# A change to a kernel

A Trainium2 kernel in raw Bass. Each change is traced through the code before it is run; then its result is given, and at the end why.

## The inputs

From the reference program:

~~~python
D_MODEL = 1024
BATCH = 1
SEQ = 128
DEPTH = 1
DEC_BATCH = 1
DEC_SEQ = 512
PAST_LEN = 128
GRID_W = 64
EPS = 1e-6
D_A = D_MODEL // 4
NH_A = 4
HD_A = D_A // NH_A
CHUNK = 128
D_B = D_MODEL // 2
HD_B = 64
NH_B = D_B // HD_B
NA_WIN_R = 8
NA_WIN_C = 16
ATTN_SCALE = HD_B ** -0.5
D_C = D_MODEL - D_A - D_B
SSM_CH = 16
SSM_G = D_C // SSM_CH
SSM_P = 64
DT_MIN = 0.001
DT_MAX = 0.1
D_IN = 2 * D_A + 3 * D_B + D_C
IN_SPLITS = (2 * D_A, 2 * D_A + D_B, 2 * D_A + 2 * D_B, 2 * D_A + 3 * D_B)
N_EXPERTS = 64
TOP_K = 8
N_EXP_GROUPS = 8
TOPK_GROUPS = 4
D_EXPERT = 256
D_SHARED = 256
ROUTE_SCALE = 2.5
MOE_BLOCK = 128
kernel_name = 'hybrid_prefix_diffusion_step'
~~~

The reference program's inputs, by name, type and shape:

~~~text
x_prompt: float32 [1, 128, 1024]
x_sample: float32 [1, 512, 1024]
cache_k: float32 [1, 1, 128, 8, 64]
cache_v: float32 [1, 1, 128, 8, 64]
state_ssm_re: float32 [1, 1, 2, 16, 64]
state_ssm_im: float32 [1, 1, 2, 16, 64]
c: float32 [1, 1024]
c_ctx: float32 [1024]
g_pre_mix: float32 [1, 1024]
g_post_mix: float32 [1, 1024]
g_pre_ffn: float32 [1, 1024]
g_post_ffn: float32 [1, 1024]
w_ada: float32 [1, 1024, 6144]
b_ada: float32 [1, 6144]
w_in: float32 [1, 1024, 2304]
w_out: float32 [1, 1024, 1024]
sgu_g: float32 [1, 256]
w_sp: float32 [1, 4, 128, 128]
b_sp: float32 [1, 4, 128]
rpb: float32 [1, 8, 15, 31]
ssm_a_re: float32 [1, 2, 16, 64]
ssm_a_im: float32 [1, 2, 16, 64]
ssm_log_dt: float32 [1, 2, 16]
ssm_b_re: float32 [1, 2, 16, 64, 16]
ssm_b_im: float32 [1, 2, 16, 64, 16]
ssm_c_re: float32 [1, 2, 16, 16, 64]
ssm_c_im: float32 [1, 2, 16, 16, 64]
ssm_d: float32 [1, 256]
w_glu: float32 [1, 256, 256]
b_glu: float32 [1, 256]
w_router: float32 [1, 1024, 64]
b_router: float32 [1, 64]
w_e_gate: float32 [1, 64, 1024, 256]
w_e_up: float32 [1, 64, 1024, 256]
w_e_down: float32 [1, 64, 256, 1024]
w_s_gate: float32 [1, 1024, 256]
w_s_up: float32 [1, 1024, 256]
w_s_down: float32 [1, 256, 1024]
~~~

## The kernel

This version passes the check below. Parts that the changes do not touch are left out, as marked.

~~~python
from contextlib import ExitStack
import numpy as np
import concourse.bass as bass
from concourse import mybir
F32 = mybir.dt.float32
BF16 = mybir.dt.bfloat16
I32 = mybir.dt.int32
ALU = mybir.AluOpType
ACT = mybir.ActivationFunctionType
AX = mybir.AxisListType
P = 128
D = 1024
KD = D // P
LAT, CTX = 512, 128
TOK = LAT + CTX
NT = TOK // P
CTX_T = NT - 1
D_A, D_B, D_C = 256, 512, 256
D_IN = 2 * D_A + 3 * D_B + D_C
# ... lines 20 to 23 left out
QC = P // GR
# ... lines 25 to 30 left out
G, NS, CH = 16, 64, 16
# ... lines 32 to 34 left out
NC = CL + CC
SL = CL + 1 + CC + 1
NR = SL - 1
# ... lines 38 to 53 left out
MASKED = -30000.0
TWO_PI = 2 * np.pi
PI_HI = 6.28125
PI_MID = 0.00193500518798828125
PI_LO = float(TWO_PI - PI_HI - PI_MID)
ROUND = 1.5 * 2.0 ** 23
class Shared:
    pass
class Chain:
    def __init__(self, sem):
        self.sem, self.n = sem, 0
    def on(self, eng):
        self.eng = eng
        return self
    def __call__(self, ins):
        self.n += 1
        ins.then_inc(self.sem, 1)
        self.eng.wait_ge(self.sem, self.n)
def project(nc, k, a):
    bank, ring, hT, ident = k.bank, k.ring, k.hT, k.ident
    scope = ExitStack()
    sem = k.scoped_sem(scope)
    sb = k.scoped(scope)
    X = k.mixed_flat.rearrange("p (t n) -> p t n", t=NT)
    cT = sb("cT", [P, 2, KD])
    cS = sb("cS", [P, KD, 32])
    sel4 = sb("sel4", [P, 2])
    pt = [sb(f"part{i}", [P, 512]) for i in range(2)]
    bT, gT = sb("bT", [P, 2, KD]), sb("gT", [P, KD])
    modT = sb("modT", [P, 2, KD, 2])
    modrow, brow, grow = (sb(n, [2, 2, 512]) for n in ("modrow", "brow", "grow"))
# ... lines 85 to 92 stand in the diff
    dd, m1, m2 = (sb(n, [P, KC])[:, :] for n in ("dd", "m1", "m2"))
    stats, mv = sb("stats", [P, NT, 6]), sb("mv", [P, NT, 2])
    grms, grstd = (sb(n, [P, NT])[:, :] for n in ("grms", "grstd"))
    bsp_in, iotas, var_ready, grms_ready, vn_ready = sem("bsp_in"), sem("iotas"), sem("var_ready"), sem("grms_ready"), sem("vn_ready")
    wsp_t, wsp_taken, gate_ready = sem("wsp_t"), sem("wsp_taken"), sem("gate_ready")
    rpbT = sb("rpbT", [NH * 15, BW + QC])
    rpb_in, skew_out = k.soft["rpb_in"], k.soft["skew_out"]
    aa = sb("aa", [GD, 2, P])
    h0s = sb("h0s", [GD, P])
    ldt = sb("ldt", [P, GD])
    BA, BB = sb("BA", [P, GD, CH]), sb("BB", [P, GD, CH])
    C1, C2 = sb("C1", [P, GD, CH]), sb("C2", [P, GD, CH])
    Dg = sb("Dg", [CH, G, CH])
    dB = sb("dB", [CH, D_C])
    pr, pim = sb("pr", [P, Q + 1, GD]), sb("pim", [P, Q + 1, GD])
    xpr, xpi = sb("xpr", [P, Q, GD]), sb("xpi", [P, Q, GD])
    wpr, wpi = sb("wpr", [P, Q, GD]), sb("wpi", [P, Q, GD])
    sm = [sb(f"sm{i}", [P, GD]) for i in range(14)]
    A, B = k.ring[3], k.mixed_flat[:, 0:GD * P]
    junk = A[:, 2048:2048 + D]
    cc = [A[:, i * 512:(i + 1) * 512].rearrange("p (q n) -> p q n", q=4) for i in range(2)]
    B1, B2 = (A[:, i * 512:(i + 1) * 512].rearrange("p (g c) -> p g c", c=CH) for i in (2, 3))
    bre_im, bim_re = (z[0:GD, :, :].rearrange("p j n -> p (j n)")[:, 0:2 * NS * CH] for z in (k.qT, k.kT))
    cm = [k.mixed_flat[:, GD * P + i * P:GD * P + (i + 1) * P] for i in range(4)]
    kF, kB = (k.mixed_flat[:, i * 256:(i + 1) * 256].rearrange("p (g c) -> p g c", c=CH) for i in (18, 19))
    c_in, x_in, bT_in = sem("c_in"), [sem(f"x_in{t}") for t in range(NT)], sem("bT_in")
    w_sem = [sem(f"w_in{i}") for i in range(5)]
    cs_zero, cs_ready = sem("cs_zero"), sem("cs_ready")
    acc_ready, acc_taken = sem("acc_ready"), sem("acc_taken")
    row_in, mod_stored = [k.soft[f"row_in{i}"] for i in range(2)], [k.soft[f"mod_stored{i}"] for i in range(2)]
    sq_done, rms_done, xn_ready = sem("sq_done"), sem("rms_done"), sem("xn_ready")
# ... lines 124 to 150 left out
    jobs += [("v", t) for t in range(NT)] + [("pc", t) for t in range(NT)]
    at = {job: n for n, job in enumerate(jobs)}
    NB = 3
    last_of = {("in", 0): ("pa", NT - 1), ("in", 1): ("q", (3, 1)), ("in", 2): ("k", (3, 1)),
               ("in", 3): ("v", NT - 1), ("in", 4): ("pc", NT - 1)}
    before = {what: [w for w, z in loads if z == slot and use_of[w] == use_of[what] - 1] for what, slot in loads}
# ... lines 157 to 162 left out
    def _(sp):
        for v, c in enumerate((a["c_ctx"].rearrange("(p k) -> p k", k=KD), a["c"][0].rearrange("(p k) -> p k", k=KD))):
            sp.dma_start(cT[:, v, :], c).then_inc(c_in, 16)
        def load(*what):
# ... lines 167 to 170 left out
            src = (w_ada if kind == "ada" else w_in)[:, :, 512 * c:512 * c + w]
            sp.dma_start(w1(what)[:, :, 0:w], src).then_inc(w_sem[slot_of[what]], 16)
# ... lines 173 to 182 left out
        def s5_load(dst, src):
            nonlocal n_in
            n_in += 1
            sp.dma_start(dst, src).then_inc(s5_in, 16)
# ... lines 187 to 208 left out
        load("ada", 7)
        load("ada", 8)
        load("ada", 9)
        load("in", 3)
        sp.wait_ge(skew_out, 16 * QC)
        for r in range(GR):
            sp.dma_start(k.skew[r * QC:(r + 1) * QC, :, :],
                         k.skewD[:, :, GR - 1 - r:2 * GR - 1 - r, :].rearrange("c h r j -> c h (r j)")).then_inc(k.skew_in, 16)
        def store(m):
            sp.dma_start(k.matD[m], B if m == 0 else A[:, :]).then_inc(mat_out, 16)
        load("ada", 10)
        sp.wait_ge(XT_taken, GD // 4)
        store(0)
        load("ada", 11)
        sp.wait_ge(K_taken, 1)
        for s in range(Q):
            sp.dma_start(k.lagD[:, :, Q - 1 - s, :], kB[s * CH:(s + 1) * CH, :, :]).then_inc(lag_out, 16)
        for s in range(Q - 1):
            sp.dma_start(k.lagD[:, :, 2 * Q - 2 - s, :], kF[s * CH:(s + 1) * CH, :, :]).then_inc(lag_out, 16)
        for m in (1, 2):
            sp.wait_ge(mats, m)
            store(m)
        load("in", 4)
        sp.wait_ge(rot_ready, 1)
        sp.dma_start(k.rotD[0], A[:, 0:GD * SL]).then_inc(rot_out, 16)
        sp.dma_start(k.rotD[1], B[:, 0:GD * SL]).then_inc(rot_out, 16)
        sp.wait_ge(acc_ready, at[("ada", 11)] + 1)
        sp.wait_ge(v_sent[0], 48)
        sp.wait_ge(v_sent[1], 32)
        grid = k.vD.rearrange("(r c) d -> r c d", c=GW)
        for t in range(4):
# ... lines 240 to 247 stand in the diff
        sp.wait_ge(k.skew_in, 16 * GR)
    @block.gpsimd
    def _(pool):
        pl = k.pool_chain.on(pool)
        pool.memset(cS[:, :, :], 0.0).then_inc(cs_zero, 1)
        pl(pool.memset(ident[:, :], 0.0))
        pl(pool.affine_select(out=ident[:, :], in_=ident[:, :], compare_op=ALU.not_equal, fill=1.0,
                              base=0, pattern=[[-1, P]], channel_multiplier=1))
        pl(pool.memset(sel4[:, :], 0.0))
        for q in range(4):
            pl(pool.affine_select(out=sel4[:, :], in_=sel4[:, :], compare_op=ALU.not_equal, fill=1.0,
                                  base=-32 * q, pattern=[[-1, 2]], channel_multiplier=1))
        pl(pool.memset(k.flip[:, :], 0.0))
        for total in (CL - 1, 2 * (CL + 1) + CC - 1):
            w = k.flip[0:NR, 0:NR]
            pl(pool.affine_select(out=w, in_=w, compare_op=ALU.not_equal, fill=1.0,
                                  base=-total, pattern=[[1, NR]], channel_multiplier=1))
        pl(pool.memset(k.flip80[:, :], 0.0))
        for total in (CL - 1, CL + NC - 1):
            w = k.flip80[0:NC, 0:NC]
            pl(pool.affine_select(out=w, in_=w, compare_op=ALU.not_equal, fill=1.0,
                                  base=-total, pattern=[[1, NC]], channel_multiplier=1))
        pool.memset(k.eps[:, :], EPS).then_inc(k.consts, 1)
        pool.iota(lane_i[:, :], pattern=[[0, 1]], base=0, channel_multiplier=1).then_inc(iotas, 1)
        pool.iota(jj[:, :], pattern=[[1, KC]], base=0, channel_multiplier=0,
                  allow_small_or_imprecise_dtypes=True).then_inc(iotas, 1)
        pl(pool.memset(rpbT[:, :], 0.0))
        pool.dma_start(rpbT[:, SHIFT + QC - 16:SHIFT + QC + 15], a["rpb"][0].rearrange("h r c -> (h r) c")).then_inc(rpb_in, 16)
        pool.wait_ge(rpb_in, 16)
        for c in range(QC):
            pool.dma_start(k.skewD[c].rearrange("h r j -> (h r) j"),
                           rpbT[:, QC - 1 - c:QC - 1 - c + BW]).then_inc(skew_out, 16)
        def fetch(c):
            part = slice(512 * c, 512 * c + 512)
            pool.dma_start(brow[:, c % 2, :], a["b_ada"][0][part].partition_broadcast(2)).then_inc(row_in[c % 2], 16)
            if c // 2 in group_gain:
                half = slice((c % 2) * 512, (c % 2) * 512 + 512)
                pool.dma_start(grow[:, c % 2, :], group_gain[c // 2][0][half].partition_broadcast(2)).then_inc(row_in[c % 2], 16)
# ... lines 286 to 288 left out
        for c in range(4, 12):
            g, par = c // 2, c % 2
            sent[par] += 16 * (1 + (g in group_gain))
            pool.wait_ge(row_in[par], sent[par])
            pool.wait_ge(acc_taken, at[("mod", c)] + 1)
            row, b, gain = modrow[:, par, :], brow[:, par, :], grow[:, par, :]
# ... lines 295 to 299 left out
            pool.dma_start(k.modD[0:2, g, par * 512:par * 512 + 512], row).then_inc(mod_stored[par], 16)
            if c + 2 < 12:
                fetch(c + 2)
        pool.wait_ge(skew_out, 16 * QC)
        for par in range(2):
            pool.wait_ge(mod_stored[par], 64)
    @block.scalar
    def _(act):
# ... lines 308 to 328 left out
        for n, (kind, i) in enumerate(jobs):
            src = bank[n % NB]
            if (kind, i) == ("pa", 3):
                s5_functions()
            if (kind, i) == ("v", 0):
                act.wait_ge(wsp_t, 1)
                act.activation(wspT[:, :, :], bank[7][:, :].rearrange("p (h n) -> p h n", h=NH_A), ACT.Copy).then_inc(wsp_taken, 1)
            if (kind, i) == ("pc", 2):
# ... lines 337 to 339 left out
            if kind == "ada":
# ... lines 341 to 345 left out
                act.activation(pt[i % 2][:, :], src[:, :], ACT.Copy).then_inc(acc_taken, 1)
            elif kind == "mod":
                if i >= 6:
                    act.wait_ge(mod_stored[i % 2], 16 * (i // 2 - 2))
                act.activation(modrow[:, i % 2, :], src[0:2, :], ACT.Copy).then_inc(acc_taken, 1)
            elif kind == "xT":
                t, h = i
                act.activation(hT[:, 4 * h:4 * h + 4, t * P:(t + 1) * P],
                               src[:, :].rearrange("p (k n) -> p k n", k=4), ACT.Copy).then_inc(acc_taken, 1)
            elif kind == "pa":
                act.activation(k.z[:, i, :], src[:, :], ACT.Gelu_apprx_tanh).then_inc(acc_taken, 1)
            elif kind in "qk":
                j, part = i
                dst = k.qT if kind == "q" else k.kT
                tok = slice(0, LAT) if part == 0 else slice(LAT, TOK)
                dst, src = dst[:, j, tok], src[:, 0:(LAT, CTX)[part]]
                if kind == "q" and part == 0:
                    dst = dst.rearrange("p (t r c) -> p r t c", t=4, c=QC)
                    src = src.rearrange("p (r t c) -> p r t c", t=4, c=QC)
                act.activation(dst, src, ACT.Copy, scale=HD ** -0.5 if kind == "q" else 1.0).then_inc(acc_taken, 1)
            elif kind == "kctx":
                act.activation(kctx[:, :], src[:, :], ACT.Copy).then_inc(acc_taken, 1)
                act.wait_ge(acc_taken, n + 1)
                act.dma_start(k.outs["new_k"][0, 0].rearrange("s h d -> s (h d)"), kctx[:, :]).then_inc(kctx_sent, 16)
            elif kind == "v":
                if i == 1:
                    act.wait_ge(kctx_sent, 16)
                if i >= 2:
                    act.wait_ge(v_sent[i % 2], 16 * (i // 2))
                dst = vt[i % 2] if i < CTX_T else k.vctx
                act.activation(dst[:, :], src[:, :], ACT.Copy).then_inc(acc_taken, 1)
                act.wait_ge(acc_taken, n + 1)
# ... lines 378 to 388 stand in the diff
    @block.vector
    def _(dve):
        v = k.dve_chain.on(dve)
        tt, ts, stt, cp = dve.tensor_tensor, dve.tensor_scalar, dve.scalar_tensor_tensor, dve.tensor_copy
        dve.wait_ge(rms_done, 1)
        v(dve.reciprocal(rstd[:, :], rms[:, :]))
        for t in range(NT):
            ts(X[:, t, :], X[:, t, :], rstd[:, t:t + 1], None, ALU.mult).then_inc(xn_ready, 1)
        dve.wait_ge(mt_ready, 4)
        dve.wait_ge(bT_in, 32)
        both = [P, 2, KD, 2]
        v(tt(modT[:, :, :, :], bank[7][:, 0:4 * KD].rearrange("p (g k v) -> p g k v", g=2, v=2),
             bT[:, :, :].unsqueeze(3).to_broadcast(both), ALU.add))
        v(stt(modT[:, 1, :, :], modT[:, 1, :, :], 1.0, gT[:, :].unsqueeze(2).to_broadcast([P, KD, 2]), ALU.add, ALU.mult))
        dve.wait_ge(acc_taken, at[("xT", (NT - 1, 1))] + 1)
        for vec, tok in ((1, slice(0, LAT)), (0, slice(LAT, TOK))):
            for kk in range(KD):
                ts(hT[:, kk, tok], hT[:, kk, tok], modT[:, 1, kk, vec:vec + 1], modT[:, 0, kk, vec:vec + 1],
                   ALU.mult, ALU.add).then_inc(h_ready, 1)
        dt, er, ph, mag1, mag8, sn, sh, ar, ai = sm[0], sm[1], sm[2], sm[3], sm[4], sm[5], sm[6], sm[7], sm[8]
        dve.wait_ge(s5_t, 1)
        dve.wait_ge(b_t, 1)
        v(cp(ar[:, :], bank[5][:, 0:GD]))
        v(cp(ai[:, :], bank[5][:, GD:2 * GD]))
        v(cp(k.h0[:, :], bank[5][:, 2 * GD:3 * GD]))
        cp(B1, bank[3].rearrange("p (c g) -> p g c", c=CH))
        early, late = (bank[z][:, lo:lo + n * GD].rearrange("p (c g) -> p g c", g=GD) for z, lo, n in b2_at)
        ts(B2[0:NS, :, 0:B2_EARLY], early[0:NS], -1.0, None, ALU.mult)
        cp(B2[NS:P, :, 0:B2_EARLY], early[NS:P])
        ts(B2[0:NS, :, B2_EARLY:CH], late[0:NS], -1.0, None, ALU.mult)
        v(cp(B2[NS:P, :, B2_EARLY:CH], late[NS:P]))
        dve.wait_ge(dt_raw, 1)
# ... lines 421 to 430 left out
        for i, dst in enumerate((C1, C2)):
            src = bank[6 - i][:, 0:4 * P] if i == 0 else bank[4][:, 0:4 * P]
            src = src.rearrange("p (g c) -> p g c", c=CH)
            ts(dst[0:NS], src[0:NS], 1.0 if i == 0 else -1.0, None, ALU.mult)
            v(ts(dst[NS:P], src[NS:P], -1.0, None, ALU.mult))
# ... lines 436 to 453 left out
        for n in (1, 2, 4):
            b = [z[:, n:n + 1, :].to_broadcast([P, n, GD]) if n > 1 else z[:, 1:2, :] for z in (pr, pim)]
            cmul(pr[:, n + 1:2 * n + 1, :], pim[:, n + 1:2 * n + 1, :], pr[:, 1:n + 1, :], pim[:, 1:n + 1, :],
                 b[0], b[1], n * GD, lambda z: z.rearrange("p (n g) -> p n g", g=GD))
        for src, xp, wp in ((pr, xpr, wpr), (pim, xpi, wpi)):
            cp(xp[:, :, G:GD], src[:, 0:Q, G:GD])
            cp(wp[:, :, 0:G], src[:, 1:Q + 1, 0:G])
            for s in range(Q):
                cp(xp[:, s, 0:G], src[:, Q - 1 - s, 0:G])
                last = cp(wp[:, s, G:GD], src[:, Q - s, G:GD])
# ... lines 464 to 479 left out
        grb, gib = (z[:, :].unsqueeze(2).to_broadcast(full) for z in (gr, gi))
# ... lines 481 to 487 left out
        def matrix(powers_r, powers_i, m1, m2, op):
            for d in range(2):
# ... lines 490 to 493 left out
                br, bi = (z[:, :, g].unsqueeze(3).to_broadcast(shape) for z in (powers_r, powers_i))
                w1_, w2_ = (z[:, g, :].unsqueeze(1).to_broadcast(shape) for z in (m1, m2))
# ... lines 496 to 500 left out
        for g in range(G):
            last = tt(Dg[:, g, :], dB[:, g * CH:(g + 1) * CH], ident[0:CH, 0:CH], ALU.mult)
# ... lines 503 to 524 left out
        while n <= CL:
            m = min(n, CL + 1 - n)
            shape = [P, GD, m]
            br, bi = (z[:, :].unsqueeze(2).to_broadcast(shape) for z in (wr, wi))
# ... lines 529 to 542 left out
        dve.wait_ge(acc_taken, at[("pa", NT - 1)] + 1)
# ... lines 544 to 574 left out
        tt(k.z[:, :, gate], k.z[:, :, gate], k.sgu_b[:, :].unsqueeze(1).to_broadcast([P, NT, D_A]),
# ... lines 576 to 583 left out
    def _(pe):
        n_job = 0
        def begin(kind, i):
            assert jobs[n_job] == (kind, i)
            if n_job >= NB:
                pe.wait_ge(acc_taken, n_job - NB + 1)
# ... lines 590 to 605 left out
        def turned_sum(c):
            pe.wait_ge(acc_taken, at[("ada", c)] + 1)
# ... lines 608 to 612 left out
        def mod(c):
            pe.wait_ge(acc_taken, at[("ada", c)] + 1)
# ... lines 615 to 618 left out
        for t in range(NT):
            pe.wait_ge(xn_ready, t + 1)
            for h in range(2):
                out = begin("xT", (t, h))
                for kk in range(4):
                    last = pe.transpose(out[:, kk * P:(kk + 1) * P], X[:, t, 4 * h + kk:D:KD], ident[:, :])
# ... lines 625 to 633 left out
        for t in range(NT):
            if t == 2:
                pe.wait_ge(s5_in, 16 * NS5)
                for i in range(2):
                    pe.transpose(bank[5][:, i * GD:(i + 1) * GD], aa[:, i, :], ident[0:GD, 0:GD])
                pe.transpose(bank[5][:, 2 * GD:3 * GD], h0s[:, :], ident[0:GD, 0:GD]).then_inc(s5_t, 1)
                for c in range(CH):
                    pe.transpose(bank[3][:, c * GD:(c + 1) * GD], bre_im[:, c:2 * NS * CH:CH], ident[0:GD, 0:GD])
                for c in range(CH):
                    z, lo, _ = b2_at[c >= B2_EARLY]
                    col = lo + (c if c < B2_EARLY else c - B2_EARLY) * GD
                    last = pe.transpose(bank[z][:, col:col + GD], bim_re[:, c:2 * NS * CH:CH], ident[0:GD, 0:GD])
                last.then_inc(b_t, 1)
                for i, out in enumerate((bank[6], bank[4])):
                    for q in range(4):
                        last = pe.transpose(out[:, q * P:(q + 1) * P], cc[i][:, q, :], ident[:, :])
# ... lines 650 to 664 left out
        def s5_turned(part):
            if part == 0:
                pe.wait_ge(X_ready, 1)
            for n in (2 * part, 2 * part + 1):
                if n >= 2:
                    pe.wait_ge(XT_taken, n - 1)
                for g in range(4):
                    last = pe.transpose(bank[3 + n % 2][:, g * P:(g + 1) * P], A[:, (4 * n + g) * P:(4 * n + g + 1) * P],
                                        ident[:, :])
# ... lines 674 to 695 left out
        def channels(w, t):
            out = begin("pc", t)
            for kk in range(KD):
                last = pe.matmul(out[:, 0:D_C], lhsT=hT[:, kk, t * P:(t + 1) * P], rhs=w[:, kk, 0:D_C],
# ... lines 700 to 733 left out
        pe.wait_ge(acc_taken, at[("k", (3, 1))] + 1)
        for j in range(4):
            last = pe.transpose(out[:, j * P:(j + 1) * P], k.kT[:, j, LAT:TOK], ident[:, :])
        end(last)
        for h in range(NH_A):
            last = pe.transpose(bank[7][:, h * P:(h + 1) * P], k.wsp[:, h, :], ident[:, :])
        last.then_inc(wsp_t, 1)
        w = weights("in", 3)
        for t in range(NT):
            out = begin("v", t)
            for kk in range(KD):
                last = pe.matmul(out[:, :], lhsT=hT[:, kk, t * P:(t + 1) * P], rhs=w[:, kk, :],
                                 start=(kk == 0), stop=(kk == KD - 1))
            end(last)
        w = weights("in", 4)
        for t in range(NT):
            channels(w, t)
        pe.wait_ge(wsp_taken, 1)
        pe.wait_ge(vn_ready, 1)
        pe.wait_ge(K_taken, 1)
        for h in range(NH_A):
            pe.matmul(bank[3 + h][:, 0:NT * HD], lhsT=wspT[:, h, :], rhs=k.z[:, :, D_A + h * HD:D_A + (h + 1) * HD],
                      start=True, stop=True).then_inc(gate_ready, 1)
    scope.close()
    k.clear_sems()
def attend(nc, k, a):
    bank, psum, ident = k.bank, k.psum, k.ident
    scope = ExitStack()
    sem = k.scoped_sem(scope)
    sb = k.scoped(scope)
    NKEY = KEYS + P
    Vw = k.Vw
    cks, cvs = sb("cks", [P, D_B]), sb("cvs", [P, D_B])
    ckT = sb("ckT", [P, 4, P])
    skew = k.skew
    bias = [sb(f"bias{i}", [P, 2, 3, KEYS]) for i in range(2)]
# ... lines 770 to 775 stand in the diff
    s_ready, max_ready, exp_ready, prob_ready = sem("s_ready"), sem("max_ready"), sem("exp_ready"), sem("prob_ready")
    t_ready, pT_ready, o_ready, o_taken = sem("t_ready"), sem("pT_ready"), sem("o_ready"), sem("o_taken")
    units = [(hp, None) for hp in range(NH // 2)] + [(hp, t) for hp in range(NH // 2) for t in range(4)]
    NU = len(units)
    lanes = [slice(0, HD), slice(HD, P)]
    block = scope.enter_context(nc.Block())
    def keys(u):
        return P if units[u][1] is None else NKEY
    def both(u):
        return psum[:, 2 * (u % 2):2 * (u % 2) + 2, 0:keys(u)]
    def query_columns(z, t):
        return z.rearrange("p (r c) -> p r c", c=GW)[:, :, QC * t:QC * (t + 1)]
    @block.sync
    def _(sp):
        sp.dma_start(cks[:, :], a["cache_k"][0, 0].rearrange("l h d -> l (h d)")).then_inc(cache_in, 16)
        sp.dma_start(cvs[:, :], a["cache_v"][0, 0].rearrange("l h d -> l (h d)")).then_inc(cache_in, 16)
        for m in range(3):
            sp.dma_start(k.ring[MAT_RING[m]][:, :], k.matD[m]).then_inc(k.mats_in, 16)
# ... lines 794 to 799 stand in the diff
    def _(pool):
        for hp in range(NH // 2):
            if hp >= 2:
                pool.wait_ge(bias_used, 4 * (hp - 1))
            for x in range(2):
                rows = skew[:, 2 * hp + x, :].rearrange("p (r j) -> p r j", j=BW)
                for kind, off in enumerate((SHIFT, SHIFT - QC // 2, SHIFT - QC)):
                    ins = pool.tensor_tensor(bias[hp % 2][:, x, kind, :].rearrange("p (r j) -> p r j", j=KC),
                                             rows[:, :, off:off + KC],
                                             k.maskA[:, kind, :].unsqueeze(1).to_broadcast([P, GR, KC]), ALU.add)
            ins.then_inc(bias_ready, 1)
    @block.scalar
    def _(act):
        act.wait_ge(ck_t, 1)
        act.activation(ckT[:, :, :], bank[7].rearrange("p (h n) -> p h n", h=4), ACT.Copy).then_inc(ck_taken, 1)
        def exps(u):
            act.wait_ge(max_ready, u + 1)
            if u >= 2:
                act.wait_ge(t_ready, u - 1)
            for x in range(2):
                last = act.activation(prob[u % 2][:, x, 0:keys(u)], both(u)[:, x, :], ACT.Exp, bias=nmax[:, u % 2, x:x + 1],
                                      accum_out=psum_[:, u % 2, x:x + 1])
            last.then_inc(exp_ready, 1)
        def transposed(u):
            act.wait_ge(t_ready, u + 1)
            if u >= 2:
                act.wait_ge(o_ready, u - 1)
            act.activation(pT[u % 2][:, :, 0:keys(u)], psum[:, 4:6, 0:keys(u)], ACT.Copy).then_inc(pT_ready, 1)
        def gated(n):
            act.wait_ge(ya_t, n + 1)
            if n < 2:
                act.activation(k.mixedT[:, n, 0:LAT], bank[n], ACT.Copy).then_inc(ya_taken, 1)
            else:
                act.activation(k.mixedT[:, 0:2, LAT:TOK], bank[0][:, 0:2 * P].rearrange("p (c n) -> p c n", c=2),
                               ACT.Copy).then_inc(ya_taken, 1)
        exps(0)
        for u in range(NU):
            if u + 1 < NU:
                exps(u + 1)
            if u == NU - 1:
                gated(0)
                gated(1)
            transposed(u)
        gated(2)
    @block.vector
    def _(dve):
        v = k.dve_chain.on(dve)
        tt, cp = dve.tensor_tensor, dve.tensor_copy
        def top(u):
            hp, t = units[u]
            dve.wait_ge(s_ready, u + 1)
            s = both(u)
            if t is not None:
                dve.wait_ge(bias_ready, hp + 1)
                tt(s[:, :, 0:KEYS], s[:, :, 0:KEYS], bias[hp % 2][:, :, KIND[t], :], ALU.add).then_inc(bias_used, 1)
                dve.wait_ge(bias_used, 4 * hp + t + 1)
            dve.tensor_reduce(nmax[:, u % 2, :], s, axis=AX.X, op=ALU.max, negate=True).then_inc(max_ready, 1)
# ... lines 857 to 864 stand in the diff
            dst = k.mixedT[:, 2 + hp, :]
            dst = dst[:, LAT:TOK] if t is None else query_columns(dst[:, 0:LAT], t)
            src = bank[6 + u % 2][:, 0:P]
            cp(dst, src if t is None else src.rearrange("p (r c) -> p r c", c=QC)).then_inc(o_taken, 1)
        top(0)
        top(1)
        for u in range(NU):
            norm(u)
            if u + 2 < NU:
                top(u + 2)
            if u >= 2:
                out(u - 2)
        out(NU - 2)
        out(NU - 1)
    @block.tensor
    def _(pe):
        def scores(u):
            hp, t = units[u]
            if u >= 2:
                pe.wait_ge(exp_ready, u - 1)
            s = both(u)
            spans = [(0, P)] if t is None else [(0, KEYS), (KEYS, NKEY)]
            for n, (lo, hi) in enumerate(spans):
                for x, lane in enumerate(lanes):
                    q, kk = k.qT[lane, hp, :], k.kT[lane, hp, :]
                    if t is None:
                        q, kk = q[:, LAT:TOK], kk[:, LAT:TOK]
                    else:
                        q = q[:, t * P:(t + 1) * P]
                        kk = ckT[lane, hp, :] if n else \
                            kk[:, 0:LAT].rearrange("p (r c) -> p r c", c=GW)[:, :, KC0[t]:KC0[t] + KC]
                    last = pe.matmul(s[:, x, lo:hi], lhsT=q, rhs=kk, start=True, stop=True)
            last.then_inc(s_ready, 1)
        def turn(u):
            pe.wait_ge(prob_ready, u + 1)
            if u >= 1:
# ... lines 901 to 907 stand in the diff
            pe.wait_ge(pT_ready, u + 1)
            if u >= 2:
                pe.wait_ge(o_taken, u - 1)
            if t == 0 and hp == 0:
                pe.wait_ge(v_in, 16 * 16)
            vals = [k.vctx] if t is None else [Vw[:, t, 0, :], Vw[:, t, 1, :], cvs]
            for n, val in enumerate(vals):
                for x, lane in enumerate(lanes):
                    last = pe.matmul(bank[6 + u % 2][lane, 0:P], lhsT=val[:, (2 * hp + x) * HD:(2 * hp + x + 1) * HD],
                                     rhs=pT[u % 2][:, x, n * P:(n + 1) * P], start=(n == 0), stop=(n == len(vals) - 1))
            last.then_inc(o_ready, 1)
        def gated(n):
            if n < 2:
                for t in range(4):
                    last = pe.transpose(bank[n][:, t * P:(t + 1) * P], k.z[:, t, n * P:(n + 1) * P], ident[:, :])
            else:
                for c in range(2):
                    last = pe.transpose(bank[0][:, c * P:(c + 1) * P], k.z[:, CTX_T, c * P:(c + 1) * P], ident[:, :])
            last.then_inc(ya_t, 1)
        scores(0)
        scores(1)
        pe.wait_ge(cache_in, 32)
        for j in range(4):
            last = pe.transpose(bank[7][:, j * P:(j + 1) * P], cks[:, j * P:(j + 1) * P], ident[:, :])
        last.then_inc(ck_t, 1)
        pe.wait_ge(ck_taken, 1)
        for u in range(NU):
            if u + 2 < NU:
                scores(u + 2)
            if u == NU - 1:
                gated(0)
                gated(1)
# ... lines 940 to 947 left out
def scan(nc, k, a):
    bank, ident, ring = k.bank, k.ident, k.ring
    scope = ExitStack()
    sem = k.scoped_sem(scope)
    sb = k.scoped(scope)
# ... lines 953 to 959 left out
    y2 = sb("y2", [P, Q, D_C])
    yT, sg = k.hT[:, 0:2, :], k.hT[:, 2, :]
    wg = sb("wg", [P, 2, D_C])
# ... lines 963 to 1002 left out
    def _(act):
        act.wait_ge(u_zero, 1)
        for n, (z, g0, m) in enumerate(halves):
            act.wait_ge(u_t, n + 1)
            src = bank[6 + n % 2][:, 0:m * NC].rearrange("p (g c) -> p g c", c=NC)
            dst = (Uf, Ub)[z]
            act.activation(dst[:, g0:g0 + m, 1:CL + 1], src[:, :, 0:CL], ACT.Copy)
            act.activation(dst[:, g0:g0 + m, CL + 2:SL], src[:, :, CL:NC], ACT.Copy).then_inc(u_taken, 1)
        def turned_back(n):
            act.wait_ge(yT_t, n + 1)
            h, t4 = n // 2, 4 * (n % 2)
            src = bank[n % 2][:, 0:4 * NR].rearrange("p (t r) -> p t r", r=NR)
            dst = yT[:, h, :].rearrange("p (r t) -> p t r", t=Q)[:, t4:t4 + 4, :]
            act.activation(dst[:, :, 0:CL], src[:, :, 0:CL], ACT.Copy)
            act.activation(dst[:, :, CL:NC], src[:, :, CL + 1:NR], ACT.Copy).then_inc(yT_taken, 1)
        for m in range(NM):
            n = m % 4
            act.wait_ge(Y_ready, m + 1)
            if m < 4:
                act.activation(yb[0:NR, n * 512:(n + 1) * 512], bank[4 + m % 2][0:NR, :], ACT.Copy).then_inc(Y_taken, 1)
# ... lines 1023 to 1039 left out
    def _(dve):
        v = k.dve_chain.on(dve)
        tt, cp = dve.tensor_tensor, dve.tensor_copy
        dve.memset(decay[:, :, 0:1], 0.0)
        v(dve.memset(decay[:, :, CL + 1:CL + 2], 0.0))
        for lo, n in ((1, CL), (CL + 2, CC)):
            cp(decay[:, :, lo:lo + n], k.decay8[:, :].unsqueeze(2).to_broadcast([P, GD, n]))
# ... lines 1047 to 1079 left out
    def _(pe):
        def channels(n):
# ... lines 1082 to 1084 left out
            for g in range(m):
                chan = k.pc[0:NC, g0 + g, :, :].rearrange("p s c -> p (s c)")
                out = bank[6 + n % 2][:, g * NC:(g + 1) * NC]
                if z == 0:
                    last = pe.transpose(out, chan, ident[0:NC, 0:NC])
# ... lines 1090 to 1092 left out
        def inputs(m):
            i, n = m // 4, m % 4
            d, b = DIRS[i], 2 * (m % 2)
            src = (Uf, Ub)[d]
# ... lines 1097 to 1099 left out
            for g in range(4):
                gd, u = d * G + 4 * n + g, src[:, 4 * n + g, :]
# ... lines 1102 to 1126 left out
        def end_states(i):
            if i:
                pe.wait_ge(st_ready, 1)
            for j, z in enumerate((cH[i], sH[i])):
                last = pe.transpose(bank[6][0:G, j * P:(j + 1) * P], z[:, :, SL - 1], ident[:, :])
            last.then_inc(fin_t, 1)
        def turn_back(n):
# ... lines 1134 to 1136 left out
            for t in range(4):
                last = pe.transpose(bank[n % 2][:, t * NR:(t + 1) * NR], y2[0:NR, t4 + t, h * P:(h + 1) * P],
                                    ident[0:NR, 0:NR])
            last.then_inc(yT_t, 1)
        pe.wait_ge(k.pc_in, 16 * Q)
# ... lines 1142 to 1185 left out
def route(nc, k, a, scope, block):
    sem, bank, ident, ring, hT = k.sem, k.bank, k.ident, k.ring, k.hT
    sb = k.scoped(scope)
# ... lines 1189 to 1221 left out
    after, word = sb("after", [P, NE]), sb("word", [P, U])
# ... lines 1223 to 1228 left out
        sem(n) for n in ("mix_ready", "mix_sq", "mix_sum", "mix_rms", "x1_ready", "x1_sq", "x1_rms"))
# ... lines 1230 to 1232 left out
        sem(n) for n in ("score_ready", "iotas4", "selb_ready", "pos_ready", "word_ready", "table_t"))
    sort_ready, sorted_ready, fresh_ready = sem("sort_ready"), sem("sorted_ready"), sem("fresh_ready")
    gu_ready, silu_ready, hid_ready, hid_t, hidT_ready, dn_ready, dn_taken = (
        sem(n) for n in ("sgu_ready", "ssilu_ready", "shid_ready", "shid_t", "shidT_ready", "sdn_ready", "sdn_taken"))
# ... lines 1237 to 1262 left out
    def _(pool):
# ... lines 1264 to 1302 left out
        for par in range(2):
            pool.wait_ge(h2_sent[par], 16 * ((NT + 1 - par) // 2))
    def shared_out(act, t):
# ... lines 1306 to 1308 left out
        act.activation(hidT[:, :, :], bank[2][:, 0:2 * P].rearrange("p (k n) -> p k n", k=2), ACT.Copy).then_inc(hidT_ready, 1)
        act.wait_ge(dn_ready, t + 1)
        for h in range(2):
            act.activation(k.accs[:, t, h * 512:(h + 1) * 512], bank[4 + h][:, :], ACT.Copy).then_inc(dn_taken, 1)
    @block.scalar
    def _(act):
        for t in range(NT):
# ... lines 1316 to 1326 left out
            for h in range(2):
                act.activation(hT[:, 4 * h:4 * h + 4, t * P:(t + 1) * P],
                               bank[4 + h][:, :].rearrange("p (k n) -> p k n", k=4), ACT.Copy).then_inc(h2_taken, 1)
# ... lines 1330 to 1341 left out
    def _(dve):
        v = k.dve_chain.on(dve)
        tt, ts, stt, cp = dve.tensor_tensor, dve.tensor_scalar, dve.scalar_tensor_tensor, dve.tensor_copy
# ... lines 1345 to 1377 left out
        v(tt(sel[:, :, :], scores[:, :, :], br[:, :].unsqueeze(1).to_broadcast(bcast), ALU.add))
# ... lines 1379 to 1385 left out
        mine, other = grp[:, :, :].unsqueeze(3).to_broadcast(full), grp[:, :, :].unsqueeze(2).to_broadcast(full)
        tt(cmp1[:, :, :, :], other, mine, ALU.is_gt)
        v(tt(cmp2[:, :, :, :], other, mine, ALU.is_equal))
        v(tt(cmp2[:, :, :, :], cmp2[:, :, :, :], low[:, :, :].unsqueeze(1).to_broadcast(full), ALU.mult))
# ... lines 1390 to 1393 left out
        v(dve.copy_predicated(msel[:, :, :].rearrange("p t (g e) -> p (t g) e", e=NE // NG),
                              gmask[:, :].unsqueeze(2).to_broadcast([P, NT * NG, NE // NG]), selg))
# ... lines 1396 to 1408 left out
        v(tt(wts[:, :, :], wts[:, :, :], winv[:, :].unsqueeze(2).to_broadcast(bcast), ALU.mult))
# ... lines 1410 to 1417 left out
        cp(visits_b[:, :], visits[:, NE:NE + 1].to_broadcast([NE, P]))
# ... lines 1419 to 1460 left out
    def _(pe):
# ... lines 1462 to 1471 left out
        def turn(t):
# ... lines 1473 to 1475 left out
            for kk in range(KD):
                last = pe.transpose(bank[4 + kk // 4][:, (kk % 4) * P:(kk % 4 + 1) * P], h2[t % 2][:, kk * P:(kk + 1) * P], ident[:, :])
# ... lines 1478 to 1505 left out
        def rest(t):
# ... lines 1507 to 1509 left out
            for kk in range(2):
                last = pe.transpose(bank[2][:, kk * P:(kk + 1) * P], hid[t % 2][:, kk:F:2], ident[:, :])
# ... lines 1512 to 1537 left out
        def table():
            pe.wait_ge(word_ready, 1)
            for u in range(U):
                last = pe.transpose(bank[3][0:1, u * P:(u + 1) * P], word[:, u:u + 1], ident[:, :])
# ... lines 1542 to 1571 left out
def experts(nc, k, a, scope, block):
    sem, bank, ident = k.sem, k.bank, k.ident
    sb = k.scoped(scope)
# ... lines 1575 to 1589 left out
        sem(n) for n in ("hot_ready", "ids_ready", "found_ready", "toks_ready", "late_ready"))
# ... lines 1591 to 1593 left out
        sem(n) for n in ("gu_ready", "silu_ready", "hid_ready", "hid_t", "hidT_ready"))
    dn_ready, yo_ready, waited = sem("dn_ready"), sem("yo_ready"), sem("waited")
# ... lines 1596 to 1676 left out
    def _(act):
        def turned(it, u):
            act.wait_ge(xg_t, it * U + u + 1)
            act.activation(xT[u % 2], bank[2][:, :], ACT.Copy).then_inc(xT_ready, 1)
# ... lines 1681 to 1684 left out
        def body(it, u, final=False):
            i, par = it * U + u, u % 2
            act.wait_ge(gu_ready, i + 1)
            act.activation(sgate[par], bank[par][:, 0:FH], ACT.Silu).then_inc(silu_ready, 1)
# ... lines 1689 to 1692 left out
            act.activation(yo[u], bank[4 + par][:, :], ACT.Copy, scale=gain[u][:, :]).then_inc(yo_ready, 1)
        every_round(act, body)
    @block.vector
    def _(dve):
        def onehot(it, u):
            i, par = it * U + u, u % 2
# ... lines 1699 to 1702 left out
            slot = k.slots[:, bass.ds(b, SB)].unsqueeze(1).to_broadcast(shape)
            place = k.place[:, bass.ds(e, 1), :].rearrange("p o t -> p (o t)").unsqueeze(2).to_broadcast(shape)
            dve.tensor_copy(info[par][:, :, 5:9], k.wparts[:, :, bass.ds(e, 1), :].rearrange("p t o n -> p t (o n)"))
            dve.tensor_tensor(hot[par][:, :, :], slot, place, ALU.is_equal).then_inc(hot_ready, 1)
        def tokens(it, u):
            i, par = it * U + u, u % 2
            dve.wait_ge(ids_ready, i + 1)
            f = found[par]
# ... lines 1711 to 1722 left out
        for par in range(2):
            dve.tensor_copy(info[par][:, :, 0:5], k.ids[:, :, :])
# ... lines 1725 to 1738 left out
        def body(it, u, final=False):
            i, par = it * U + u, u % 2
            dve.wait_ge(silu_ready, i + 1)
            dve.tensor_tensor(hid[par], sgate[par], bank[par][:, FH:F], ALU.mult).then_inc(hid_ready, 1)
            dve.wait_ge(hid_t, i + 1)
            dve.tensor_copy(hidT[par], bank[7][:, 0:P].rearrange("p (k n) -> p k n", k=2)).then_inc(hidT_ready, 1)
# ... lines 1745 to 1751 left out
    def _(pe):
        def ids(it, u):
            i, par = it * U + u, u % 2
# ... lines 1755 to 1757 left out
            for t in range(NT):
                for h in range(2):
                    last = pe.matmul(bank[6][h * SB:(h + 1) * SB, 0:9], lhsT=hot[par][:, t, :], rhs=info[par][:, t, :],
                                     start=(t == 0), stop=(t == NT - 1))
            last.then_inc(ids_ready, 1)
        def turn(it, u):
# ... lines 1764 to 1767 left out
            for j in range(4):
                last = pe.transpose(bank[2][:, j * P:(j + 1) * P], xg[u][:, j * P:(j + 1) * P], ident[:, :])
            last.then_inc(xg_t, 1)
        def gate_up(it, u):
            i, par = it * U + u, u % 2
# ... lines 1773 to 1777 left out
            for kk in range(KD):
                lhsT = xT[par][:, (kk % 4) * P + (kk // 4) * SB:(kk % 4) * P + (kk // 4 + 1) * SB]
                for h in range(2):
                    last = pe.matmul(bank[par][h * SB:(h + 1) * SB, 0:F].rearrange("p (x f) -> p x f", x=2), lhsT=lhsT,
# ... lines 1782 to 1784 left out
        def body(it, u, final=False):
            i, par = it * U + u, u % 2
# ... lines 1787 to 1790 left out
            pe.transpose(bank[7][:, 0:P], hid[par], ident[:, :]).then_inc(hid_t, 1)
# ... lines 1792 to 1800 left out
            for kk in range(2):
                for h in range(2):
                    last = pe.matmul(bank[4 + par][h * SB:(h + 1) * SB, :], lhsT=hidT[par][:, kk, :],
# ... lines 1804 to 1817 left out
def combine(nc, k, a):
    scope = ExitStack()
    sb = k.scoped(scope)
    gate = k.gates
    bank, ident = k.bank, k.ident
# ... lines 1823 to 1835 left out
    summed, right_ready, left_ready, sums_sq, total_ready, rms_ready, scaled, out_ready = (
        k.sem(n) for n in ("summed", "right_ready", "left_ready", "sums_sq", "total_ready", "rms_ready", "scaled", "out_ready"))
# ... lines 1838 to 1856 left out
    def _(pe):
        for t in range(NT):
            if t >= 2:
                pe.wait_ge(scaled, t - 1)
                pe.wait_ge(sums_sq, 2 * (t - 1))
            spans = [(2 * (t % 2), DV, DV + 512), (2 * (t % 2) + 1, DV + 512, D)]
            for b, lo, hi in spans:
                pe.matmul(bank[b][:, 0:hi - lo], lhsT=ident[:, :], rhs=k.accs[:, t, lo:hi], start=True, stop=False)
            for piece, (first, end) in enumerate(pieces[t]):
                pe.wait_ge(parts_in[t][piece], 16)
                for j in range(first, end):
                    for b, lo, hi in spans:
                        last = pe.matmul(bank[b][:, 0:hi - lo], lhsT=ident[:, :], rhs=stage[t % NS_][:, j * D + lo:j * D + hi],
# ... lines 1870 to 1884 left out
    def _(dve):
# ... lines 1886 to 1904 left out
        def finish(t):
            dve.wait_ge(sums_sq, 2 * t + 2)
            dve.tensor_tensor(total[:, t:t + 1], ss[:, t, 0:1], ss[:, t, 1:2], ALU.add).then_inc(total_ready, 1)
            dve.tensor_tensor(gated[t % 2][:, DV:D], right(t), gate[t == CTX_T][:, DV:D], ALU.mult).then_inc(scaled, 1)
            dve.wait_ge(rms_ready, t + 1)
            v(dve.reciprocal(rstd[:, t:t + 1], rms[:, t:t + 1]))
            dve.wait_ge(scaled, t + 1)
# ... lines 1912 to 1928 left out
def build(nc, ins, outs):
    ctx = ExitStack()
    with ctx:
        def sem(name):
            return ctx.enter_context(nc.semaphore(name))
        def scoped(stack):
            def sb(name, shape, dt=F32):
                return stack.enter_context(nc.sbuf_tensor(name, shape, dt))
            return sb
        def dram(name, shape):
            return nc.dram_tensor(name, shape, F32, kind="Internal").ap()
        k = Shared()
        k.outs = outs
        k.sem, k.scoped = sem, scoped
        local = []
        def scoped_sem(stack):
            def new(name):
                s = stack.enter_context(nc.semaphore(name))
                local.append(s.num)
                return s
            return new
        def clear_sems():
            nums = sorted(local)
            assert nums == list(range(nums[0], nums[-1] + 1))
            with nc.Block() as block:
                @block.sync
                def _(sp):
                    sp.sem_clear(range(nums[0], nums[-1] + 1))
            local.clear()
        k.scoped_sem, k.clear_sems = scoped_sem, clear_sems
        k.psum = ctx.enter_context(nc.psum_tensor("banks", [P, 8, 512], F32))
        k.bank = [k.psum[:, i, :] for i in range(8)]
        k.modD = dram("modD", [2, 6, D])
        k.vD = dram("vD", [LAT, D_B])
        k.pcD = dram("pcD", [TOK, D_C])
        k.lagD = dram("lagD", [CH, G, 2 * Q - 1, CH])
        k.matD = dram("matD", [3, P, GD * P])
        k.rotD = dram("rotD", [2, P, GD * SL])
        k.skewD = dram("skewD", [QC, NH, 15, BW])
        k.h2D = dram("h2D", [2 * TOK, 512])
        k.yD = dram("yD", [2 * TOPK * TOK, 512])
# ... lines 1970 to 1976 stand in the diff
        soft = ["rpb_in", "skew_out"] + [f"{n}{i}" for n in ("row_in", "mod_stored") for i in range(2)]
        k.soft = {name: sem(name) for name in soft}
        k.gate_in, k.out_sent = sem("gate_in"), sem("out_sent")
        sb = scoped(ctx)
        k.ident, k.flip, k.flip80, k.eps = sb("ident", [P, P]), sb("flip", [P, NR]), sb("flip80", [P, NC]), sb("eps", [P, 1])
        k.h0, k.decay8 = sb("h0", [P, GD]), sb("decay8", [P, GD])
        k.hT = sb("hT", [P, KD, TOK])
        k.near = k.hT[:, :, :].rearrange("p k n -> p (k n)")[:, 3 * TOK:3 * TOK + G * P].rearrange("p (g n) -> p g n", g=G)
        k.rings = sb("rings", [P, U, 2 * KD * F])
        k.ring = [k.rings[:, i, :] for i in range(U)]
        k.Vw = k.ring[0].rearrange("p (t h d) -> p t h d", t=4, h=2)
        k.mixedT = sb("mixedT", [P, KD, TOK])
        k.mixed_flat = k.mixedT[:, :, :].rearrange("p k n -> p (k n)")
        k.accs = k.mixed_flat.rearrange("p (t n) -> p t n", t=NT)
        early = ExitStack()
        sb = scoped(early)
        k.pc = sb("pc", [P, G, Q, CH])
        mid = ExitStack()
        sb = scoped(mid)
        k.z = sb("z", [P, NT, 2 * D_A])
        k.qT, k.kT = sb("qT", [P, 4, TOK]), sb("kT", [P, 4, TOK])
        k.vctx = sb("vctx", [P, D_B])
        k.sgu_b, k.wsp = sb("sgu_b", [P, D_A]), sb("wsp", [P, NH_A, P])
        k.maskA, k.skew = sb("maskA", [P, 3, KC]), sb("skew", [P, NH, GR * BW])
        a = ins
        project(nc, k, a)
        attend(nc, k, a)
        mid.close()
        scan(nc, k, a)
        early.close()
        sb = scoped(ctx)
        k.x1 = sb("x1", [P, NT, D])
        k.downs = sb("downs", [P, U, 2 * D])
        k.dn = [k.downs[:, i, :] for i in range(U)]
        k.gates = [sb(f"gates{i}", [P, D]) for i in range(2)]
# ... lines 2012 to 2032 left out
~~~

## The check

Each version is built for the chip and then run in the instruction-level simulator with its race detector on. The run must end, and the outputs must be finite and agree with the reference within bounds. A version can fail by a data race, a semaphore race, a deadlock, NaN or inf, wrong values, a read of memory that it has not written, or a refusal by the build. The simulator fills memory that was never written with NaN and refuses most reads of bytes that still belong to an earlier tile.

## Change 1, to the kernel above

~~~diff
--- before.py
+++ after.py
@@ -85,8 +85,7 @@
     ss, rms, rstd = (sb(n, [P, NT]) for n in ("ss", "rms", "rstd"))
     vt = [sb(f"v_tile{i}", [P, D_B]) for i in range(2)]
     kctx = vt[1]
-    pct = [sb(f"pc_tile{i}", [P, D_C]) for i in range(2)]
-    pc_sent = [sem(f"pc_sent{i}") for i in range(2)]
+    pct = [k.pc[:, 2 * t:2 * t + 2, :, :].rearrange("p g s c -> p (g s c)") for t in range(NT)]
     bsp, jj = sb("bsp", [P, NH_A]), sb("jj", [P, KC])
     lane_i, cq = sb("lane_i", [P, 1], I32), sb("cq", [P, 1])
     wspT = k.wsp
@@ -240,8 +239,6 @@
             for r in range(4):
                 sp.dma_start(k.Vw[r * KC:(r + 1) * KC, t, :, :],
                              grid[r:GR:4, KC0[t]:KC0[t] + KC, :].rearrange("h c d -> c h d")).then_inc(k.v_in, 16)
-        for par in range(2):
-            sp.wait_ge(pc_sent[par], 16 * ((NT + 1 - par) // 2))
         sp.wait_ge(rot_out, 32)
         sp.wait_ge(lag_out, 16 * (2 * Q - 1))
         sp.wait_ge(mat_out, 48)
@@ -378,11 +375,9 @@
                 to = k.vD[i * P:(i + 1) * P, :] if i < CTX_T else k.outs["new_v"][0, 0].rearrange("s h d -> s (h d)")
                 act.dma_start(to, dst[:, :]).then_inc(v_sent[i % 2], 16)
             elif kind == "pc":
-                if i >= 2:
-                    act.wait_ge(pc_sent[i % 2], 16 * (i // 2))
-                act.activation(pct[i % 2][:, :], src[:, 0:D_C], ACT.Copy).then_inc(acc_taken, 1)
+                act.activation(pct[i], src[:, 0:D_C], ACT.Copy).then_inc(acc_taken, 1)
                 act.wait_ge(acc_taken, n + 1)
-                act.dma_start(k.pcD[i * P:(i + 1) * P, :], pct[i % 2][:, :]).then_inc(pc_sent[i % 2], 16)
+                act.dma_start(k.pcD[i * P:(i + 1) * P, :], pct[i]).then_inc(k.pc_sent, 16)
         act.wait_ge(kctx_sent, 16)
         act.wait_ge(v_sent[0], 48)
         act.wait_ge(v_sent[1], 32)
@@ -770,6 +765,7 @@
     prob = [sb(f"prob{i}", [P, 2, NKEY]) for i in range(2)]
     pT = [sb(f"pT{i}", [P, 2, NKEY]) for i in range(2)]
     nmax, psum_, pinv = (sb(n, [P, 2, 2]) for n in ("nmax", "psum_", "pinv"))
+    scaled = [sb(f"scaled{i}", [P, 2, P]) for i in range(2)]
     cache_in, v_in = sem("cache_in"), k.v_in
     bias_ready, bias_used = sem("bias_ready"), sem("bias_used")
     ck_t, ck_taken, ya_t, ya_taken = sem("ck_t"), sem("ck_taken"), sem("ya_t"), sem("ya_taken")
@@ -794,6 +790,7 @@
         for s in range(Q):
             sp.dma_start(k.near[s * CH:(s + 1) * CH, :, :].rearrange("p g (t c) -> p g t c", c=CH),
                          k.lagD[:, :, Q - 1 - s:2 * Q - 1 - s, :]).then_inc(k.near_in, 16)
+        sp.wait_ge(k.pc_sent, 16 * NT)
         for s in range(Q):
             sp.dma_start(k.pc[0:NC, :, s, :], k.pcD.rearrange("(i s) (g c) -> s i g c", s=Q, c=CH)[s]).then_inc(k.pc_in, 16)
     @block.gpsimd
@@ -857,8 +854,10 @@
         def norm(u):
             dve.wait_ge(exp_ready, u + 1)
             v(dve.reciprocal(pinv[:, u % 2, :], psum_[:, u % 2, :]))
-            p = prob[u % 2][:, :, 0:keys(u)]
-            tt(p, p, pinv[:, u % 2, :].unsqueeze(2).to_broadcast([P, 2, keys(u)]), ALU.mult).then_inc(prob_ready, 1)
+            if u >= 2:
+                dve.wait_ge(t_ready, u - 1)
+            tt(scaled[u % 2][:, :, :], ident[:, :].unsqueeze(1).to_broadcast([P, 2, P]),
+               pinv[:, u % 2, :].unsqueeze(2).to_broadcast([P, 2, P]), ALU.mult).then_inc(prob_ready, 1)
         def out(u):
             hp, t = units[u]
             dve.wait_ge(o_ready, u + 1)
@@ -901,7 +900,8 @@
                 pe.wait_ge(pT_ready, u)
             for x in range(2):
                 for n in range(keys(u) // P):
-                    last = pe.transpose(bank[4 + x][:, n * P:(n + 1) * P], prob[u % 2][:, x, n * P:(n + 1) * P], ident[:, :])
+                    last = pe.matmul(bank[4 + x][:, n * P:(n + 1) * P], lhsT=prob[u % 2][:, x, n * P:(n + 1) * P],
+                                     rhs=scaled[u % 2][:, x, :], start=True, stop=True)
             last.then_inc(t_ready, 1)
         def values(u):
             hp, t = units[u]
@@ -1970,7 +1970,7 @@
         k.pool_chain, k.act_chain, k.dve_chain = (Chain(sem(n)) for n in ("pool_chain", "act_chain", "dve_chain"))
         k.consts = sem("consts")
         k.mats_in, k.near_in, k.skew_in, k.v_in = sem("mats_in"), sem("near_in"), sem("skew_in"), sem("v_in")
-        k.pc_in = sem("pc_in")
+        k.pc_in, k.pc_sent = sem("pc_in"), sem("pc_sent")
         k.wout_in = [sem(f"wout_in{i}") for i in range(2)]
         k.gu_in = [sem(f"gu_in{i}") for i in range(U)]
         k.dn_in = [sem(f"dn_in{i}") for i in range(U)]
~~~

### Trace

1. The diff, in order.
 - `pct`: two private `[P, D_C]` tiles become five views of `k.pc`, groups `2t:2t+2`. The two local `pc_sent` semaphores go.
 - `project` sync: the tail waits on `pc_sent[0]` and `pc_sent[1]` go.
 - `project` scalar, kind `pc`: the reuse wait goes, the write goes to `pct[i]`, and the DMA increments `k.pc_sent` by 16.
 - `attend`: new SBUF `scaled0` and `scaled1`, each `[P, 2, P]` fp32.
 - `attend` sync: `sp.wait_ge(k.pc_sent, 16 * NT)` before the loads into `k.pc`.
 - `norm(u)`: `prob` is no longer scaled in place. `scaled[u % 2] = ident * pinv` is written after a wait on `t_ready`.
 - `turn(u)`: the transpose becomes a matmul with `rhs=scaled`, into banks 4 and 5.
 - `build`: `k.pc_sent` is created as a persistent semaphore.

2. Shape of the `pct` views. `k.pc` is `[P, G, Q, CH]`. A channel tile holds 16 channels times 8 steps, which agrees with `chan` being transposed to 128 rows. Two groups give 2 * 8 * 16 = 256 = `D_C` contiguous elements. t=0 takes groups 0:2, t=2 takes 4:6, t=4 takes 8:10, all below 16. The five views are disjoint, and `(g s c)` merges into one 256-element run that matches `src[:, 0:D_C]`. The meaning of g, s and c does not matter here, since the DMA only copies the 256 values to `k.pcD[i * P:(i + 1) * P, :]`.

3. Can a tile be overwritten before it is sent, now that `act.wait_ge(pc_sent[i % 2], ...)` is gone? Trips i=0..4 write five different regions, once each. No slot is used twice, so the removed wait guarded nothing that remains. Each send still follows `act.wait_ge(acc_taken, n + 1)`, which covers the activation just issued. Bank reuse still goes through `acc_taken` in `begin`.

4. Who else touches `k.pc` while the sends are in flight? The printed scratch views of `project` lie in `k.ring[3]`, `k.mixed_flat`, `k.qT`, `k.kT` and `k.wsp`; none lies in `k.pc`. The first other writer is the load loop `sp.dma_start(k.pc[0:NC, :, s, :], k.pcD...)` in `attend`. `k.pc` belongs to `early`, which closes after `scan`, so `project`'s `scope.close()` does not free the source of an unfinished DMA. Several ranges of `project` are left out, and the printed lines show no other use.

5. Does the moved wait cover both hazards? The sends give 5 * 16 = 80 increments, and the wait asks for 16 * 5 = 80. The Trainium skill's DMA page warns that DMAs sharing one semaphore can fill an intermediate count with each other's early completions. Here the threshold is the total of everything that ever increments the semaphore, so 80 can be reached only when all five have landed. At that point all reads of `pct` and all writes of `pcD` are finished. The wait sits on sync, directly before the eight loads on the same queue, so both the DRAM read after write and the SBUF write after read are ordered. It closes at `sp.wait_ge(k.pc_sent, 16 * NT)`.

6. Could the clear at the end of `project` hit a pending increment? `clear_sems` clears only numbers collected by `scoped_sem`. `k.pc_sent` comes from plain `sem(...)` in `build`, so it is outside that list. The locals lose two members and no persistent allocation is printed between them, so the assertion about a contiguous range is not broken by the printed lines. The tail waits for `kctx_sent` and `v_sent` remain, and those sources, `k.vctx` apart, are in `project`'s scope. The persistent count grows by one; the total cannot be formed from the printed lines.

7. Algebra of the new matmul. `lhsT` is `prob[:, x, n*P:(n+1)*P]`, with K = 128 queries and M = 128 keys. `rhs` is `scaled`, K = 128 by N = 128. With out = lhsT.T @ rhs, out[m, q] = sum over k of prob[k, m] * ident[k, q] * pinv[k] = prob[q, m] * pinv[q]. That is the normalised, transposed probability, the same as before. Zero entries multiply only exponentials, which are bounded by about 1 because `nmax` is subtracted, so no 0 * inf arises. All K rows of both operands are written: `scaled` over its full `[P, 2, P]`, `prob` over `0:keys(u)`.

8. PSUM use. With `keys(u)` = 128 there is one piece; otherwise `vals` has three pieces, giving columns 0:384 of bank 4 + x, inside 512. Each matmul has `start=True, stop=True`. Per the Trainium skill's PSUM page the first-matmul flag clears bits over the bank but not data, and no later matmul accumulates on an earlier piece, so the three pieces survive. The output is fp32, 128 columns, both operands fp32 in SBUF: legal. `pe.wait_ge(pT_ready, u)` still frees banks 4 and 5.

9. Order for `scaled`. `norm(0)` and `norm(1)` write slots 0 and 1 for the first time. `norm(2)` waits for `t_ready` >= 1, which is the end of `turn(0)`, the last reader of slot 0. A middle `norm(9)` waits for 8, the end of `turn(7)`, slot 1. With NU = 4 + 16 = 20, `norm(19)` waits for 18, the end of `turn(17)`. The increment sits on the last matmul, and matmuls complete in program order per the TensorE page. The reader waits for `prob_ready` >= u + 1, raised by the write itself.

10. Does the new wait close a cycle? `norm(u)` first waits for `exp_ready` >= u + 1. `exps(u)` itself waits for `t_ready` >= u - 1 when u >= 2. So the new threshold is already met when vector reaches it, and no new dependence is added.

11. `prob` is now written by scalar and read by tensor with no vector write between. Is the pair ordered? Vector waits for `exp_ready` before it issues the `scaled` write, and tensor waits for that write's `prob_ready`. The chain is transitive. In the other direction `exps(u + 2)` waits for `t_ready` >= u + 1, the end of `turn(u)`. For `exps(19)` the bound is 18, again `turn(17)`.

12. `pinv` on one engine. The reciprocal goes through the chain `v(...)`, which waits before the `tensor_tensor` reads it, as the Vector page's warning on same-engine reads requires. `norm(u + 2)` rewrites the slot only after `exp_ready` >= u + 3, which needs `turn(u)`, which needs this tensor_tensor to be complete. `psum_` is protected the same way. The operands of the new tensor_tensor are `[P, 2, P]` broadcasts, all from partition 0, so the different-quadrant hang does not apply. `ident` is written in `project` and persists.

13. Space in `attend`. The growth is 2 * 1024 B. Its own tiles are 4096 (`cks`, `cvs`) + 2048 (`ckT`) + 12288 (`bias`) + 6144 + 6144 + 2048, about 32.8 KB with the small ones. `project` stands on the same persistent base, with `part` 4096, three row tiles 12288, `v_tile` 4096, the four S5 matrices 8192, powers and their shuffles 6400, `sm` 1792 and more, above 36 KB before the rest. `project` fits, even with its extra 2 KiB before, so `attend` fits.

14. Weighing. No printed line leads to a fault. The riskiest access is the reload of `k.pc` from `k.pcD` while sends from `project` may still run, and the wait for the full 80 closes it. The second is the reuse of `scaled`, closed by the `t_ready` wait. The residue is an unseen use of `k.pc` in `project` or the semaphore total. The forecast is a pass.

Verdict before the run: it passes the check (chance of passing: 90 in 100).

### Result

The version passed the check. It also gave the right result on a Trainium2 chip.

## Why change 1 passed

A near version failed with a data race:

~~~text
RaceCondition: Single-core race (core 0)
WRITE(prob1) without proper synchronization with prior op READ(pc_tile0) that updates pc_sent0 to 48, but this WRITE only waited on pc_sent0 >= 32. The prior op is SDMA packets on HWDGE queue of Activation (qActDynamicHW) engines 0,1,2,3,4,5,6,7,8,9,10,11,12,13,14,15 (#10 on engine 0).
Prior Instruction I-514 : ACT DMACopy wait:S[acc_taken]>=62 out=[dt.float32@pcD_set+131072:[[256, 128], [1, 256]]] in=[dt.float32@pc_tile0_set:[[256, 128], [1, 256]]] queue=qActDynamicHW mode=Copy oob_is_err=True cce_op=AluOpType.bypass single_packet=False ant_dge_precooked=True  update:S[pc_sent0]+=16
[cut]
~~~

From that version to this one (the hunks that bear on the fault; one other is left out):

~~~diff
--- before.py
+++ after.py
@@ -86,6 +86,5 @@
     vt = [sb(f"v_tile{i}", [P, D_B]) for i in range(2)]
     kctx = vt[1]
-    pct = [sb(f"pc_tile{i}", [P, D_C]) for i in range(2)]
-    pc_sent = [k.soft[f"pc_sent{i}"] for i in range(2)]
+    pct = [k.pc[:, 2 * t:2 * t + 2, :, :].rearrange("p g s c -> p (g s c)") for t in range(NT)]
     bsp, jj = sb("bsp", [P, NH_A]), sb("jj", [P, KC])
     lane_i, cq = sb("lane_i", [P, 1], I32), sb("cq", [P, 1])
@@ -377,9 +376,7 @@
                 act.dma_start(to, dst[:, :]).then_inc(v_sent[i % 2], 16)
             elif kind == "pc":
-                if i >= 2:
-                    act.wait_ge(pc_sent[i % 2], 16 * (i // 2))
-                act.activation(pct[i % 2][:, :], src[:, 0:D_C], ACT.Copy).then_inc(acc_taken, 1)
+                act.activation(pct[i], src[:, 0:D_C], ACT.Copy).then_inc(acc_taken, 1)
                 act.wait_ge(acc_taken, n + 1)
-                act.dma_start(k.pcD[i * P:(i + 1) * P, :], pct[i % 2][:, :]).then_inc(pc_sent[i % 2], 16)
+                act.dma_start(k.pcD[i * P:(i + 1) * P, :], pct[i]).then_inc(k.pc_sent, 16)
         act.wait_ge(kctx_sent, 16)
         act.wait_ge(v_sent[0], 48)
@@ -794,6 +791,5 @@
             sp.dma_start(k.near[s * CH:(s + 1) * CH, :, :].rearrange("p g (t c) -> p g t c", c=CH),
                          k.lagD[:, :, Q - 1 - s:2 * Q - 1 - s, :]).then_inc(k.near_in, 16)
-        for par in range(2):
-            sp.wait_ge(k.soft[f"pc_sent{par}"], 16 * ((NT + 1 - par) // 2))
+        sp.wait_ge(k.pc_sent, 16 * NT)
         for s in range(Q):
             sp.dma_start(k.pc[0:NC, :, s, :], k.pcD.rearrange("(i s) (g c) -> s i g c", s=Q, c=CH)[s]).then_inc(k.pc_in, 16)
~~~

The sends of the `pc` tiles to `k.pcD` may still be reading SBUF when `project` ends. Its sync tail no longer has `sp.wait_ge(pc_sent[par], ...)`, and `scope.close()` then frees the local tiles for `attend`.

The near version kept local sources, `pct = [sb(f"pc_tile{i}", ...)]`, and waited for the last send of each only in `attend`'s sync block. Its message names the last send of `pc_tile0`, which raises `pc_sent0` to 48. A WRITE to `prob1` follows, ordered only after `pc_sent0 >= 32`, the value of the reuse wait `16 * (i // 2)` at i = 4. The tile had been freed and its bytes given to `prob1`, and a wait on sync held back no other engine's writes. In the kernel before the change the tail waits, 48 and 32, protected those bytes.

Here the source is `k.pc[:, 2 * t:2 * t + 2, :, :]`. `k.pc` belongs to `early`, which closes only after `scan`, so no `attend` tile can receive its bytes. The one printed writer in `attend` is the reload from `k.pcD`, and `sp.wait_ge(k.pc_sent, 16 * NT)` comes first on that queue. 80 is the sum of all five sends; the Trainium skill's DMA page says that only the full count shows that the data has landed. The rule that decides comes from the code and the message: the next writer of a tile's bytes must be ordered after the DMA that reads them, also when the tile has been freed and its bytes given to another.

The trace in hindsight. The forecast was right. Step 4 decided it, with "`project`'s `scope.close()` does not free the source of an unfinished DMA". Step 5 closed the reload with 5 * 16 = 80, and step 6 kept `k.pc_sent` out of the clear. The recounts agree: thresholds 1, 8 and 18 for `scaled`, and 32768 bytes for the listed `attend` tiles. Steps 4 and 13 leaned on left-out lines, for other uses of `k.pc` and for sizes. The pass settles that nothing unseen in `project` races with the views and that semaphores and space suffice. The chip's right result is reported separately.

To carry over. When a DMA's completion wait moves past the close of the scope that owns its source tile, check that the source lives in an allocation that outlasts the DMA, and that its next writer waits for the full total of the semaphore.
